# A change to a kernel

A Trainium2 kernel in raw Bass. Each change is traced through the code before it is run; then its result is given, and at the end why.

## The inputs

From the reference program:

~~~python
D_MODEL = 1024
BATCH = 1
SEQ = 256
DEPTH = 2
DEC_BATCH = 8
DEC_SEQ = 4
PAST_LEN = 2048
PAGE_SIZE = 128
N_META = 16
CONV_WIDTH = 31
D_CONV = D_MODEL
N_HEADS = D_MODEL // 64
QK_NOPE = 64
QK_ROPE = 32
V_HEAD = 64
KV_LORA = 4 * QK_NOPE
Q_LORA = D_MODEL // 2
ROPE_BASE = 10000.0
Q_BLOCK = 128
D_FF = 2816
N_EXPERTS = 8
TOP_K = 2
D_EXPERT = 7 * D_MODEL // 2
N_CONV_LAYERS = (DEPTH + 1) // 2
N_ATTN_LAYERS = DEPTH // 2
N_DENSE_LAYERS = (DEPTH + 1) // 2
N_MOE_LAYERS = DEPTH // 2
ALPHA = (2.0 * DEPTH) ** 0.25
BETA = (8.0 * DEPTH) ** -0.25
SM_SCALE = (QK_NOPE + QK_ROPE) ** -0.5
LN_EPS = 1e-5
RMS_EPS = 1e-6
kernel_name = 'conformer_mla_hybrid_decode_step'
~~~

The reference program's inputs, by name, type and shape:

~~~text
x_prompt: float32 [1, 256, 1024]
x_sample: float32 [8, 4, 1024]
state_conv: float32 [1, 8, 30, 1024]
cache_ckv: float32 [1, 160, 128, 256]
cache_krope: float32 [1, 160, 128, 32]
page_table: int32 [8, 16]
meta_tokens: float32 [16, 1024]
conv_w_in: float32 [1, 1024, 2048]
conv_b_in: float32 [1, 2048]
conv_w_dw: float32 [1, 31, 1024]
conv_b_dw: float32 [1, 1024]
conv_ln_g: float32 [1, 1024]
conv_ln_b: float32 [1, 1024]
conv_w_out: float32 [1, 1024, 1024]
mla_w_in: float32 [1, 1024, 800]
mla_g_q: float32 [1, 512]
mla_g_kv: float32 [1, 256]
mla_w_uq: float32 [1, 512, 16, 96]
mla_w_uk: float32 [1, 256, 16, 64]
mla_w_uv: float32 [1, 256, 16, 64]
mla_w_out: float32 [1, 16, 64, 1024]
ffn_w_gu: float32 [1, 1024, 5632]
ffn_w_down: float32 [1, 2816, 1024]
moe_w_router: float32 [1, 1024, 8]
moe_w_gu: float32 [1, 8, 1024, 7168]
moe_w_down: float32 [1, 8, 3584, 1024]
ln_g: float32 [2, 2, 1024]
ln_b: float32 [2, 2, 1024]
~~~

## The kernel

This version passes the check below. Parts that the changes do not touch are left out, as marked.

~~~python
from contextlib import ExitStack
import numpy as np
import concourse.bass as bass
from concourse import mybir
F32 = mybir.dt.float32
F32R = mybir.dt.float32r
I32 = mybir.dt.int32
ALU = mybir.AluOpType
ACT = mybir.ActivationFunctionType
AX = mybir.AxisListType.X
P = 128
D = 1024
DC = D // P
SEQ, N_META, DEC_B, DEC_T = 256, 16, 8, 4
T_P = SEQ + N_META
# ... lines 16 to 21 left out
HEADS, NOPE, ROPE, VH = 16, 64, 32, 64
# ... lines 23 to 26 left out
NEXP, DEXP = 8, 3584
# ... lines 28 to 34 left out
TAIL = T - TAIL0
QT = T_P - TAIL0
PE_TAPS = 15
DIAGS = 28
SLOTS = P
MAX_JOBS = 12
WIDE = 1024
STEPS = -(-DEXP // WIDE)
HALVES = [min(WIDE, DEXP - WIDE * s) // 512 for s in range(STEPS)]
JOB_UNITS = 6 * sum(HALVES)
RAW, SPLIT = 6, 3
# ... lines 46 to 52 left out
U_MOUT = U_UQ + 4
U_MOE = U_MOUT + 4
# ... lines 55 to 60 left out
    order, first = [], {}
    def add(kind, s):
        first[kind, s] = len(order)
        order.extend((kind, s, part) for part in range(2 * HALVES[s]))
# ... lines 65 to 75 left out
SILU_AFTER = {last_unit("gate", s): s for s in range(STEPS)}
HID_AFTER = {last_unit("up", s): s for s in range(STEPS)}
TURN_AFTER = {FIRST["gate", s + 1] + (1 if HALVES[s + 1] == 2 else 0): s for s in range(STEPS - 1)}
# ... lines 79 to 89 stand in the diff
        for key in pattern:
# ... lines 91 to 104 stand in the diff
    add("yy", {"y": ("down", x, d)})
    return seq
FIRST_SEQ = first_jobs_schedule()
FIRST_UNITS = [unit for unit in FIRST_SEQ if unit[0] in ("gate", "up", "down")]
assert len(FIRST_UNITS) == FIRST_JOBS * JOB_UNITS
GATES, UPS, DOWNS, TURNS = {}, {}, {}, {}
# ... lines 111 to 124 left out
SPLIT_NO = {k: i for i, k in enumerate(k for k, unit in enumerate(FIRST_UNITS) if unit[1] == "H")}
SPLIT_FIRST = len(SPLIT_NO)
# ... lines 127 to 136 stand in the diff
assert VEC_ROWS <= P
def rope_tables():
# ... lines 139 to 145 left out
def build(nc, x_prompt, x_sample, state_conv, cache_ckv, cache_krope, page_table, meta_tokens,
# ... lines 147 to 185 left out
    ones = cst("ones", [P, P])
    before = cst("before", [P, P])
# ... lines 188 to 202 left out
    gate = cv("gate", [P, 2, T])
# ... lines 204 to 207 left out
    xtok = cv("xtok", [P, 3, D])
# ... lines 209 to 279 left out
    xt = mo("xt", [P, 3, D])
# ... lines 281 to 304 left out
    jobf = mo("jobf", [P, MAX_JOBS + 2])
# ... lines 306 to 317 left out
    g_hi = me("g_hi", [P, DC, SLOTS], F32R)
    g_lo = me("g_lo", [P, DC, SLOTS], F32R)
# ... lines 320 to 322 left out
    xrow = me("xrow", [P, D])
    y_row = me("y_row", [P, D])
    gbc = me("gbc", [P, D])
# ... lines 326 to 332 stand in the diff
    lgT = sg[0:NEXP, 512:512 + T]
# ... lines 334 to 340 stand in the diff
    last_t = place("last_t", A0 + 5632, [P, 3, SLOTS])
    comb = place("comb", A0 + 7168, [P, 3 * P])
    zrow = place("zrow", A0 + 4 * ACTV + 1024, [P, D])
    y_tok = [xt[:, 0], xt[:, 1], xt[:, 2], half_p[:], sg_p[:], hh_p[:]]
    rows_in = nc.dram_tensor("rows_in", [(MAX_JOBS + 1) * SLOTS, D], F32, kind="Internal").ap()
    rows_out = nc.dram_tensor("rows_out", [(MAX_JOBS + 1) * SLOTS, D], F32, kind="Internal").ap()
    ps = ctx.enter_context(nc.psum_tensor("ps", [P, 8, 512], F32))
# ... lines 348 to 361 left out
    x_ld = sem("x_ld")
    hist_ld = sem("hist_ld")
    consts_made = sem("consts_made")
# ... lines 365 to 368 left out
    unit_used = sem("unit_used")
# ... lines 370 to 419 left out
    rt_dve = sem("rt_dve")
    rt_logits = sem("rt_logits")
    rt_act = sem("rt_act")
    rt_const = sem("rt_const")
# ... lines 424 to 426 left out
    f_gt, f_gh, f_gl, f_sm, f_sp, f_hm, f_hp, f_t, f_th, f_tl, f_ts, f_fl = [
# ... lines 428 to 432 left out
    y_st = sem("y_st")
    slots_ready = sem("slots_ready")
    rows_lo = sem("rows_lo")
    rows_sent = sem("rows_sent")
    rows_ld = sem("rows_ld")
# ... lines 438 to 493 left out
    def moe_slot_base(s):
        return 32 * len([u for u in range(U_MOE) if u % RAW == s])
# ... lines 496 to 502 stand in the diff
        if u == ROPE_U:
            o = out[:, 0:UNIT].rearrange("p (c a r b n) -> p c a r b n", c=8, a=2, r=4, b=2)
# ... lines 505 to 547 left out
    def first_raw_wait(engine, k):
        i = raw_place(k)
        if k >= SWITCH:
            engine.wait_ge(first_ready(k), moe_raw_target(k - SWITCH, 0))
        else:
            engine.wait_ge(first_ready(k), (moe_slot_base(i) if i < RAW else 0) + 16 * (k // F_RAW + 1))
    def wait_place_free(engine, k):
        q = last_in_place(k)
        engine.wait_ge(unit_used, U_MOE + (0 if q is None else q + 1))
# ... lines 557 to 564 left out
        return bass.AP(tensor=a.tensor, offset=a.offset, ap=[a.ap[0], [HIST + DEC_T, DEC_B], [1, DEC_T], [1, TAPS]])
    def tap_row(m):
        return w_dw[:, m].unsqueeze(1).unsqueeze(1).broadcast_to([P, DEC_B, DEC_T, TAPS])
    def page_of(engine, s, p):
        at = slice(s * PAGES + p, s * PAGES + p + 1) if isinstance(s, int) else bass.ds(s * PAGES + p, 1)
# ... lines 570 to 586 stand in the diff
        for b in range(2):
            sp.dma_start(hist[0:half, b], state_conv[0, 4 * b:4 * b + 4].rearrange("s t d -> (s t) d")).then_inc(hist_ld, 16)
        for u in range(2, U_GU):
            load(u)
        gu_v = f_gu.rearrange("(c p) (a j n) -> p c a j n", p=P, a=2, n=P)
        with sp.Fori(0, 3) as it:
            for r in range(6):
                u = U_GU + r
                sp.wait_ge(lo_done, it * 6 + (u - RAW + 1))
                v = slot(u, UNIT).rearrange("p (c a n) -> p c a n", c=8, a=2)
                for a in range(2):
                    sp.dma_start(v[:, :, a, :], gu_v[:, :, a, bass.ds(it * 6 + r, 1), :].rearrange("p c j n -> p c (j n)")
                                 ).then_inc(raw_ready[u % RAW], 16)
# ... lines 600 to 620 left out
        with sp.Fori(1, DEC_B // 2) as it:
            for b in range(2):
                numbers = page_numbers(it * 2 + b)
                sp.wait_ge(s_pv, it * 2 + (b - 1))
# ... lines 625 to 637 left out
            return src
        def fetch_unit(to, src, ready):
# ... lines 640 to 646 stand in the diff
            if k == 0:
                sp.wait_ge(lo_done, U_MOE)
            if k >= RAW:
                wait_place_free(sp, k)
# ... lines 651 to 657 stand in the diff
            e = sp.value_load(jobi[0:1, at], min_val=0, max_val=NEXP - 1)
            gate, down = gate_src(e), down_src(e)
            for k, (kind, s, part) in enumerate(ORDER):
                u = U_MOE + k
                if after_first and k < RAW:
                    wait_place_free(sp, len(FIRST_UNITS) + k)
                else:
                    sp.wait_ge(lo_done, j * JOB_UNITS + (SPLIT_FIRST + u - RAW + 1))
                fetch_unit(slot(u, UNIT), down(s, part) if kind == "down" else gate(kind, s, part), raw_ready[u % RAW])
# ... lines 667 to 675 stand in the diff
        sp.dma_start(y_prompt[0, P - N_META:2 * P - N_META], acc[:, 1]).then_inc(stores, 16)
        sp.wait_ge(fin_out, 3)
        sp.dma_start(y_prompt[0, 2 * P - N_META:SEQ], acc[0:QT, 2]).then_inc(stores, 16)
        sp.dma_start(y_sample.rearrange("b t d -> (b t) d"), acc[QT:TAIL, 2]).then_inc(stores, 16)
    @block.gpsimd
    def _(pool):
        nc.gpsimd.memset(ident[:], 1.0).then_inc(consts_made, 1)
        nc.gpsimd.memset(ones[:], 1.0).then_inc(consts_made, 1)
        nc.gpsimd.memset(before[:], 1.0).then_inc(consts_made, 1)
        nc.gpsimd.memset(u_p[:, :, 0:HIST], 0.0).then_inc(consts_made, 1)
        nc.gpsimd.memset(eps[:, 0:1], LN_EPS).then_inc(consts_made, 1)
        nc.gpsimd.memset(zrow[:], 0.0).then_inc(zrow_made, 1)
        nc.gpsimd.memset(eps[:, 1:2], RMS_EPS).then_inc(consts_made, 1)
        pool.wait_ge(consts_made, 6)
        nc.gpsimd.affine_select(out=ident[:], in_=ident[:], compare_op=ALU.is_equal, fill=0.0, base=0,
                                pattern=[[-1, P]], channel_multiplier=1).then_inc(consts_made, 1)
        nc.gpsimd.affine_select(out=before[:], in_=before[:], compare_op=ALU.is_gt, fill=0.0, base=0,
                                pattern=[[1, P]], channel_multiplier=-1).then_inc(consts_made, 1)
# ... lines 694 to 711 left out
        pool.wait_ge(unit_used, U_MOUT)
# ... lines 713 to 722 left out
        nc.gpsimd.memset(lt8[:], 1.0).then_inc(rt_const, 1)
        nc.gpsimd.memset(valid[:], 0.0).then_inc(rt_const, 1)
        nc.gpsimd.memset(lg[:], 0.0).then_inc(rt_const, 1)
        nc.gpsimd.iota(jobf[:], pattern=[[1, MAX_JOBS + 2]], base=0, channel_multiplier=0,
# ... lines 727 to 738 stand in the diff
        nc.gpsimd.memset(valid[0:TAIL, 2], 1.0).then_inc(rt_const, 1)
        pool.wait_ge(rt_act, 6)
        pool.wait_ge(y_st, ZERO_STORES * 16)
        pool.wait_ge(slots_ready, 1)
        for b, (t0, n) in enumerate(TB):
            for o in range(2):
                pool.indirect_dma_start(out=rows_in, out_offset=bass.IndirectOffsetOnAxis(ap=slot_i[0:n, 0, o, b:b + 1], axis=0),
# ... lines 746 to 752 stand in the diff
                       allow_small_or_imprecise_dtypes=True).then_inc(slot_made, 1)
        pool.wait_ge(f_st, 2 * FIRST_JOBS * 16)
# ... lines 755 to 761 left out
    def _(act):
        own = [0]
        def chain(ins):
            own[0] += 1
            ins.then_inc(act_own, 1)
            act.wait_ge(act_own, own[0])
        flat = [conv_b_in[0].rearrange("(r p) -> r p", p=P), ln_g.rearrange("a b (c p) -> (a b c) p", p=P),
# ... lines 769 to 774 stand in the diff
        act.dma_start(pages[:], page_table.rearrange("(o b) n -> o (b n)", o=1)).then_inc(const_ld, 16)
        def split(u, it=None, late=False):
# ... lines 777 to 779 left out
            act.wait_ge(raw_ready[u % RAW], raw_target(u) + (0 if it is None else it * 32))
            if u >= SPLIT:
                act.wait_ge(unit_used, extra + (u - SPLIT + 1))
# ... lines 783 to 786 left out
        for c in range(DC):
# ... lines 788 to 790 left out
            nc.scalar.activation(x_hi[:, c], ps[:, 4 + c % 4, 0:T], ACT.Copy).then_inc(xin_raw, 1)
        for u in range(AHEAD):
            split(u)
        act.dma_start(new_conv_s[0, :, 0:HIST - DEC_T], state_conv[0, :, DEC_T:HIST]).then_inc(stores, 16)
        def clear_rows(i):
# ... lines 796 to 802 stand in the diff
        def diagonals(m):
            for t in range(PE_TAPS):
                q = m * PE_TAPS + t
                if q >= DIAGS:
                    act.wait_ge(diag_used, q - DIAGS + 1)
                nc.scalar.activation(diag[:, q % DIAGS], ident[:], ACT.Copy, scale=w_dw[:, m, t:t + 1]).then_inc(diag_ready, 1)
        act.wait_ge(consts_made, 8)
        act.wait_ge(vec_ready, 1)
        act.wait_ge(taps_ready, 1)
        for m in range(8):
            split(U_CIN + m + AHEAD)
            act.wait_ge(unit_used, U_CIN + m + 1)
# ... lines 815 to 981 left out
        for i in range(4):
            at, of = tail_values(x_hi, i)
# ... lines 984 to 993 left out
        for i in range(6):
# ... lines 995 to 998 left out
            nc.scalar.activation(xt[0:n, b, 512 * hf:512 * hf + 512], ps[0:n, ROW_BANKS[i], :], ACT.Copy).then_inc(rt_act, 1)
        act.wait_ge(rt_dve, 1)
        nc.scalar.activation(tk[:, 3], tk[:, 2], ACT.Exp).then_inc(rt_act, 1)
        def y_out(j):
            act.wait_ge(unit_used, j * JOB_UNITS + (FIRST_JOBS * JOB_UNITS + U_MOE))
# ... lines 1004 to 1010 stand in the diff
        def split_moe(k, j):
            u = U_MOE + k
            act.wait_ge(raw_ready[u % RAW], moe_raw_target(RAW + k, j))
            act.wait_ge(unit_used, j * JOB_UNITS + (FIRST_JOBS * JOB_UNITS + u - SPLIT + 1))
            nc.scalar.activation(w_hi[:, u % SPLIT], raw[:, u % RAW], ACT.Copy).then_inc(hi_done, 1)
        def split_first(k):
            n = SPLIT_NO[k]
            first_raw_wait(act, k)
            act.wait_ge(unit_used, U_MOE + max([q + 1 for q in SPLIT_NO if SPLIT_NO[q] == n - F_SPLIT], default=0))
            nc.scalar.activation(w_hi[:, n % F_SPLIT], first_raw(k), ACT.Copy).then_inc(hi_done, 1)
# ... lines 1021 to 1028 stand in the diff
            gathered_upper(c)
            if c == 3:
                split_first(1)
        for k in range(len(FIRST_UNITS) + 1):
# ... lines 1033 to 1043 left out
            if e in GATES:
                x, s = GATES[e]
                act.wait_ge(unit_used, U_MOE + e + 1)
                if x == "H":
                    nc.scalar.activation(sg[:, 0:512], ps[:, 0, :], ACT.Silu)
# ... lines 1049 to 1063 stand in the diff
            if len(FIRST_UNITS) <= k + AHEAD < len(FIRST_UNITS) + AHEAD:
                split_moe(k + AHEAD - len(FIRST_UNITS), 0)
            if e in TURNS and e != ROWS_AFTER:
                x, s = TURNS[e]
                act.wait_ge(f_t, len([q for q in TURNS if q <= e]))
                if x == "H":
                    nc.scalar.activation(hT_hi[:, 0:4], ps[:, 2, :].rearrange("p (c s) -> p c s", s=SLOTS), ACT.Copy)
                    nc.scalar.activation(hT_x[:], ps[:, 3, 0:256].rearrange("p (c s) -> p c s", s=SLOTS), ACT.Copy).then_inc(f_th, 1)
# ... lines 1072 to 1074 left out
        def job(j, last=False):
            for k in range(JOB_UNITS):
# ... lines 1077 to 1087 left out
                if k - 1 in TURN_AFTER:
                    s = TURN_AFTER[k - 1]
                    act.wait_ge(m_hT, j * STEPS + (s + 1))
                    to, of = turned(s)
# ... lines 1092 to 1116 left out
    def _(v):
        V = nc.vector
        n_own = [0]
        def mark(ins):
            n_own[0] += 1
            ins.then_inc(dve, 1)
        def settle():
            v.wait_ge(dve, n_own[0])
        def chain(ins):
            mark(ins)
            settle()
# ... lines 1128 to 1423 left out
        def v_lower(s, b, g):
            v.wait_ge(s_vh, s * 4 + (g + 1))
            part = slice(4 * g, 4 * g + 4)
# ... lines 1427 to 1501 left out
        for i in range(4):
            v.wait_ge(ln_hi, DC * 3 + 4 + i + 1)
            at, of = tail_values(x_lo, i)
            V.tensor_tensor(at, of, tail_values(x_hi, i)[0].bitcast(F32), ALU.subtract).then_inc(x_split, 1)
# ... lines 1506 to 1512 left out
        def acc_start(b):
            n = TB[b][1]
            ins = V.tensor_scalar(acc[0:n, b], xt[0:n, b], ALPHA, None, ALU.mult)
            if b == 2:
                ins.then_inc(rt_dve, 1)
        def rows_lower_part(b):
# ... lines 1519 to 1525 stand in the diff
        mark(V.tensor_copy(lg[:, 0:2], ps[:, 4, 0:2 * NEXP].rearrange("p (b e) -> p b e", e=NEXP)))
        chain(V.tensor_copy(lg[0:TAIL, 2], ps[0:TAIL, 4, 2 * NEXP:3 * NEXP]))
# ... lines 1528 to 1544 left out
        V.tensor_tensor(tk[:, 2], tk[:, 1], tk[:, 0], ALU.subtract).then_inc(rt_dve, 1)
# ... lines 1546 to 1548 left out
        key, rank_e, heavy, light, sign, over, more, plain, dyn, first_row, limit_, shift = [ex[:, i] for i in range(12)]
        square, by_first, tokens = [P, NEXP, NEXP], [P, FIRST_JOBS, NEXP], [P, 3, NEXP]
        chain(V.scalar_tensor_tensor(out=key, in0=counts, scalar=float(NEXP), in1=eidx[:], op0=ALU.mult, op1=ALU.subtract))
        chain(V.tensor_tensor(cmp2[:], key.unsqueeze(1).broadcast_to(square), key.unsqueeze(2).broadcast_to(square), ALU.is_gt))
# ... lines 1553 to 1559 stand in the diff
        mark(V.scalar_tensor_tensor(out=over, in0=sign, scalar=-float(HALF), in1=counts, op0=ALU.mult, op1=ALU.add))
# ... lines 1561 to 1575 stand in the diff
        mark(V.tensor_tensor(keyt[:], position, key.unsqueeze(1).broadcast_to(tokens), ALU.is_ge))
        chain(V.scalar_tensor_tensor(out=first_row, in0=first_row, scalar=float(HALF), in1=dyn, op0=ALU.mult, op1=ALU.add))
        chain(V.tensor_tensor(shift, shift, first_row, ALU.subtract))
# ... lines 1579 to 1584 left out
        for b, (t0, n) in enumerate(TB):
            chain(V.tensor_scalar(picks[0:n, b], place_no[0:n], tk[0:n, 6, b:b + 1], None, ALU.is_equal))
            V.scalar_tensor_tensor(out=picks[0:n, b], in0=place_no[0:n], scalar=tk[0:n, 7, b:b + 1], in1=picks[0:n, b].bitcast(F32),
                                   op0=ALU.is_equal, op1=ALU.add).then_inc(rt_dve, 1)
        rows_lower_part(1)
        rows_lower_part(2)
        def job_table():
# ... lines 1592 to 1597 left out
            V.tensor_copy(jobi[:], jobf[:]).then_inc(table_ready, 1)
# ... lines 1599 to 1603 left out
        def rows_lower(n, bank):
            v.wait_ge(m_gh, n)
            V.tensor_tensor(g_lo[:], ps[:, bank:bank + 2, :].rearrange("p b (c s) -> p (b c) s", s=SLOTS), g_hi[:].bitcast(F32), ALU.subtract
                            ).then_inc(m_gl, 1)
# ... lines 1608 to 1616 stand in the diff
            V.tensor_tensor(w_lo[:, u % SPLIT], raw[:, u % RAW], w_hi[:, u % SPLIT].bitcast(F32), ALU.subtract).then_inc(lo_done, 1)
        def split_first(k):
            n = SPLIT_NO[k]
            v.wait_ge(hi_done, U_MOE + n + 1)
            V.tensor_tensor(w_lo[:, n % F_SPLIT], first_raw(k), w_hi[:, n % F_SPLIT].bitcast(F32), ALU.subtract).then_inc(lo_done, 1)
# ... lines 1622 to 1627 left out
        for k in range(len(FIRST_UNITS) + 1):
# ... lines 1629 to 1639 left out
            if e in UPS:
                x, s = UPS[e]
                v.wait_ge(unit_used, U_MOE + e + 1)
# ... lines 1643 to 1653 left out
            if e in TURNS and TURNS[e][0] == "H":
                v.wait_ge(f_th, TURN_N[TURNS[e]] + 1)
                V.tensor_tensor(hT_lo[:, 0:4], ps[:, 2, :].rearrange("p (c s) -> p c s", s=SLOTS), hT_hi[:, 0:4].bitcast(F32), ALU.subtract
                                ).then_inc(f_tl, 1)
# ... lines 1658 to 1664 stand in the diff
            chain(V.tensor_scalar(rows_f, pick_no, -1.0, minus_row[:, 0:1], ALU.min, ALU.subtract))
            mark(V.tensor_tensor(slot_of, pick_no[:, 0], pick_no[:, 1], ALU.max))
# ... lines 1667 to 1678 left out
        def job(j, last=False):
            for k in range(JOB_UNITS):
# ... lines 1681 to 1699 left out
                if k - 1 in TURN_AFTER:
                    s = TURN_AFTER[k - 1]
                    v.wait_ge(m_hTc, j * STEPS + (s + 1))
                    to, of = turned(s)
# ... lines 1704 to 1739 left out
    def _(pe):
# ... lines 1741 to 1744 left out
        def linear(u, g, nk, layout, xh, xl, it=None, first=True, last=True, free=True, chunks=None, arrive=False):
# ... lines 1746 to 1759 left out
            m.then_inc(unit_used, 1)
        def pairs(w):
# ... lines 1762 to 1769 stand in the diff
            for t0, n in TB:
                m = nc.tensor.transpose(ps[:, 4 + c % 4, t0:t0 + n], xtok[0:n, t0 // P, P * c:P * c + P], ident[0:n, 0:n])
            m.then_inc(xpose, 1)
        pe.wait_ge(tap_ld, 16)
        for c in range(DC):
            m = nc.tensor.transpose(ps[:, 3, TAPS * c:TAPS * c + TAPS], tap_rows[:, P * c:P * c + P], ident[0:TAPS, 0:TAPS])
# ... lines 1776 to 1781 stand in the diff
            for _ in range(n):
                nc.tensor.matmul(ps[:, bank, :], idle_w[:], idle_w[:].unsqueeze(1).broadcast_to([P, 4, P]), start=True, stop=True,
                                 skip_group_check=True)
# ... lines 1785 to 1793 left out
        def taps(m):
# ... lines 1795 to 1799 left out
            for t in range(PE_TAPS):
# ... lines 1801 to 1803 left out
                nc.tensor.matmul(ps[:, 6 + m % 2, 0:T_P], d, u_p[:, m, t:t + T_P], start=t == 0, stop=t == PE_TAPS - 1,
                                 skip_group_check=True).then_inc(diag_used, 1)
# ... lines 1806 to 1857 left out
        for c in range(DC):
            cs = slice(P * (c % 4), P * (c % 4) + P)
            nc.tensor.matmul(ps[HALF:HALF + HIST, 6 + c // 4, cs], u_p[:, c, T_P:T_P + HIST], ident[:], start=True, stop=True,
                             skip_group_check=True)
# ... lines 1862 to 1876 left out
        def down(i):
# ... lines 1878 to 1942 left out
        def tail_latents():
            for h in range(HEADS):
                a, r0 = h % 2, NOPE * (h % 2)
# ... lines 1946 to 1951 left out
        def scores(j):
# ... lines 1953 to 1963 left out
            for q0, n, c0 in ((0, P, 0), (P, 2 * P, P)):
                for a in range(2):
                    r0 = 32 * ((2 * j + a) % 4)
# ... lines 1967 to 1978 left out
        def turn(j):
# ... lines 1980 to 1988 left out
        def pv(j):
# ... lines 1990 to 1994 left out
            for a in range(2):
                h, r0, bank = 2 * j + a, VH * a, 6 + j % 2
# ... lines 1997 to 2051 left out
        def page_scores(s, b, g):
# ... lines 2053 to 2056 left out
            nc.tensor.matmul(ps[:, bank, q0:q0 + 4 * NQ], kr4[:, g % 2], qsr[b][:].rearrange("p a q -> p (a q)"), start=True, stop=False,
                             skip_group_check=True)
            for p in range(4):
                out = ps[:, bank, q0 + NQ * p:q0 + NQ * p + NQ]
                for c in range(RC):
                    m = nc.tensor.matmul(out, kt[:, g % 2, p, P * c:P * c + P], qs[b][:, c], start=False, stop=c == RC - 1,
                                         skip_group_check=True)
# ... lines 2064 to 2080 left out
        def turn_outputs(s):
# ... lines 2082 to 2084 left out
            nc.tensor.matmul(ps[:, 5, 2 * NQ:3 * NQ], o_sb[:, LORA:LORA + 1].broadcast_to([P, P]), fold[:], start=True, stop=True,
                             skip_group_check=True).then_inc(s_fin, 1)
# ... lines 2087 to 2118 left out
        for h in range(HEADS):
            r0 = VH * (h % 2)
# ... lines 2121 to 2159 left out
        def plain_pair(out, x, w, start, stop):
            for a in range(2):
                m = nc.tensor.matmul(out(a), x, w(a), start=start, stop=stop, skip_group_check=True)
            return m
# ... lines 2164 to 2194 left out
        def half_rows(bank, n):
            return lambda a: ps[HALF * a:HALF * a + HALF, bank, 0:n]
        def columns(w, c0, n):
            return lambda a: w[:, c0 + n * a:c0 + n * a + n]
# ... lines 2199 to 2210 left out
        def large_unit(k, kind, s, part):
            w = first_raw(k)
            first_raw_wait(pe, k)
            for q in range(2 if kind == "down" else 4):
                if kind == "down":
                    c = 2 * part + q
                    at = HALF * (c // 2)
                    plain_pair(half_rows(6, 512), hT_x[:, c % 2, at:at + HALF], columns(w, WIDE * q, 512),
                               s == 0 and c == 0, s == 2 * STEPS - 2 and c == 3)
                else:
# ... lines 2221 to 2227 stand in the diff
                wh, wl = w_hi[:, SPLIT_NO[k] % F_SPLIT, at], w_lo[:, SPLIT_NO[k] % F_SPLIT, at]
                if kind == "down":
# ... lines 2230 to 2235 left out
        def small_unit(k, kind, x, s, part):
            w, n = first_raw(k), wide(x, s)
            if kind == "down":
                for q in range(2):
                    c = 2 * part + q
                    at = HALF * (c // (2 * n))
                    m = plain_pair(half_rows(7, 512), hT_s[:, c % (2 * n), at:at + HALF], columns(w, WIDE * q, 512),
                                   s == 0 and c == 0, s == STEPS - 1 and c == 4 * n - 1)
# ... lines 2244 to 2250 stand in the diff
        for kind, x, s, part in FIRST_SEQ:
            if kind == "turn":
                turn_first(x, s)
                continue
            if kind == "rows":
                pe.wait_ge(rows_ld, 16)
# ... lines 2257 to 2260 left out
                    gather(c)
            if kind == "up" and part == 0 and k in TURNED_BEFORE:
                pe.wait_ge(f_tl, TURNED_BEFORE[k][0])
# ... lines 2264 to 2271 stand in the diff
                last_job = pe.value_load(jobi[0:1, MAX_JOBS + 1:MAX_JOBS + 2], min_val=NEXP - FIRST_JOBS - 1, max_val=MAX_JOBS - FIRST_JOBS - 1)
            if x == "H":
# ... lines 2274 to 2277 left out
            m.then_inc(unit_used, 1)
            k += 1
        def job(j, last=False):
            for k, (kind, s, part) in enumerate(ORDER):
# ... lines 2282 to 2285 left out
                if kind == "gate" and part == 0 and s >= 1:
                    pe.wait_ge(m_sg, j * STEPS + s)
                if kind == "up" and part == 0 and s >= 1:
                    pe.wait_ge(m_h, j * STEPS + s)
# ... lines 2290 to 2321 left out
                if k == NEXT_AFTER and not last:
                    pe.wait_ge(rows_ld, j * 16 + 32)
# ... lines 2324 to 2334 left out
        for b, (t0, n) in enumerate(TB):
            for h in range(2):
                if h == 1 and b == 0:
                    pe.wait_ge(last_dve, 1 + 3 + 1)
                m = nc.tensor.matmul(ps[0:n, COMB_BANKS[b] + h, :], comb[:, t0:t0 + n], y_row[:, 512 * h:512 * h + 512],
                                     start=True, stop=True, skip_group_check=True)
# ... lines 2341 to 2347 stand in the diff
        'ffn_w_gu', 'ffn_w_down', 'moe_w_router', 'moe_w_gu', 'moe_w_down', 'ln_g', 'ln_b']
_OUTS = [(1, SEQ, D), (DEC_B, DEC_T, D), (1, 1, HIST, D), (1, DEC_B, HIST, D), (1, 1, T_P, LORA), (1, 1, T_P, ROPE),
         (1, DEC_B, DEC_T, LORA), (1, DEC_B, DEC_T, ROPE)]
def kernel(**inputs):
# ... lines 2352 to 2356 left out
    for name, a in [(n, np.ascontiguousarray(inputs[n])) for n in _INS] + [("cos_t", cos_t), ("sin_t", sin_t)]:
        arrays["in_" + name] = a
        args.append(nc.dram_tensor("in_" + name, a.shape, mybir.dt.from_np(a.dtype), kind="ExternalInput").ap())
    for i, shape in enumerate(_OUTS):
        args.append(nc.dram_tensor(f"out_{i}", shape, F32, kind="ExternalOutput").ap())
# ... lines 2362 to 2364 left out
~~~

## The check

Each version is built for the chip and then run in the instruction-level simulator with its race detector on. The run must end, and the outputs must be finite and agree with the reference within bounds. A version can fail by a data race, a semaphore race, a deadlock, NaN or inf, wrong values, a read of memory that it has not written, or a refusal by the build. The simulator fills memory that was never written with NaN and refuses most reads of bytes that still belong to an earlier tile.

## Change 1, to the kernel above

~~~diff
--- before.py
+++ after.py
@@ -79,11 +79,17 @@
 TURN_AFTER[FIRST["down", STEPS - 2] + 1] = STEPS - 1
 NEXT_AFTER = last_unit("up", STEPS - 1)
 HALF = SLOTS // 2
-FIRST_JOBS = 3
+SMALL_AFTER = (2, 2, 1, 2, 2, 1, 2)
+FIRST_JOBS = 4
+SMALL = "ABC"
 def wide(x, s):
     return 1 if x == "H" else HALVES[s]
 def first_jobs_schedule():
-    small = [(x, d) for x in "AB" for d in range(STEPS)]
+    small = [(x, d) for x in SMALL for d in range(STEPS)]
+    phases, left_h, left_s = [], [("H", h) for h in range(2 * STEPS - 1)], list(small)
+    for n in SMALL_AFTER:
+        phases += [left_h.pop(0)] + [left_s.pop(0) for _ in range(n)]
+    assert not left_h and not left_s
     seq = []
     def add(pattern, stages):
         left = {key: [stage + (part,) for part in range(2 * wide(*stage[1:]))] for key, stage in stages.items()}
@@ -91,14 +97,17 @@
             if left.get(key):
                 seq.append(left[key].pop(0))
         assert not any(left.values())
-    for h in range(2 * STEPS - 1):
-        stages = {"g": ("gate", "H", h), "u": ("up", "H", h)}
-        if h:
-            stages["y"] = ("down",) + small[h - 1]
-        add("gygyuyuy", stages)
-        seq.append(("turn", "H", h, 0))
-        add("aaaadbbbbd", {"a": ("gate",) + small[h], "b": ("up",) + small[h], "d": ("down", "H", h)})
-        seq.append(("turn",) + small[h] + (0,))
+    for n, (x, d) in enumerate(phases[:-1]):
+        before = phases[n - 1] if n else None
+        if x == "H":
+            stages = {"g": ("gate", x, d), "u": ("up", x, d)}
+            if before:
+                stages["y"] = ("down",) + before
+            add("gygyuyuy", stages)
+        else:
+            add("aaaadbbbbd" if before[0] == "H" else "aayyaabbyybb", {"a": ("gate", x, d), "b": ("up", x, d),
+                                                                      "d" if before[0] == "H" else "y": ("down",) + before})
+        seq.append(("turn", x, d, 0))
     x, d = small[-1]
     add("aayybbyy", {"a": ("gate", x, d), "b": ("up", x, d), "y": ("down",) + small[-2]})
     seq += [("turn", x, d, 0), ("rows", x, d, 0)]
@@ -127,10 +136,12 @@
 SWITCH = len(FIRST_UNITS) - RAW
 F_RAW, F_SPLIT = 8, 2
 TABLE_AT = 8
-PLACES = 5 * HALF
-FLUSHED = {"A": 0, "H": 1, "B": 2}
-assert SWITCH % F_RAW == 0 and JOB_UNITS % RAW == 0 and SPLIT_FIRST % F_SPLIT == 0
-assert sorted(FLUSHED, key=lambda x: max(k for k, unit in DOWNS.items() if unit[0] == x)) == ["A", "H", "B"]
+PLACES = SLOTS + FIRST_JOBS * HALF
+FIRST_ROWS = SMALL + "H"
+LAST_DOWNS = {k: x for k, (x, s) in DOWNS.items() if s == (2 * STEPS - 2 if x == "H" else STEPS - 1)}
+FLUSHED = {x: i for i, x in enumerate(LAST_DOWNS.values())}
+FLUSH_BEFORE = {"B": "A", "C": "B"}
+assert SWITCH % RAW == 0 and JOB_UNITS % RAW == 0 and SPLIT_FIRST % F_SPLIT == 0
 VEC_N = [2 * DC, 4 * DC, 4 * DC, DC, DC, DC, QLORA // P, RC]
 VEC_AT = [(sum(VEC_N[:i]), n) for i, n in enumerate(VEC_N)]
 VEC_ROWS = sum(VEC_N)
@@ -326,7 +337,7 @@
     bbc = me("bbc", [P, D])
     sqt = place("sqt", A0, [P, D])
     gx = Region(A0 + ACTV + 24 * KB, Z0)
-    g_s = gx("g_s", [P, 3, DC, HALF])
+    g_s = gx("g_s", [P, FIRST_JOBS, DC, HALF])
     sgx = gx("sgx", [P, 256])
     hhx = gx("hhx", [P, 256])
     place_no = sg[:, 0:PLACES]
@@ -334,7 +345,7 @@
     GATHER_HI, GATHER_LO = (4, 6, 2), (5, 7, 3)
     COMB_BANKS = (0, 2, 6)
     ADD_AFTER = {12: (0,), 19: (1,), 25: (2,), JOB_UNITS - 2: (3, 4, 5)}
-    y_s = {x: xt[:, i, 0:512] for i, x in enumerate("ABH")}
+    y_s = {x: xt[:, i % 3, 512 * (i // 3):512 * (i // 3) + 512] for i, x in enumerate(FIRST_ROWS)}
     stat = place("stat", A0 + 4 * KB, [P, 3, 4])
     lastw = place("lastw", A0 + 4352, [P, 12, 3])
     slot_no = place("slot_no", A0 + 4608, [P, SLOTS])
@@ -496,7 +507,7 @@
     def moe_raw_target(k, j):
         u = U_MOE + k
         first = (u % RAW - U_MOE) % RAW
-        in_first = 16 * SWITCH // F_RAW
+        in_first = 16 * len([q for q in range(SWITCH) if q % F_RAW == u % RAW])
         return moe_slot_base(u % RAW) + in_first + 16 * ((k - first) // RAW + 1) + j * (16 * JOB_UNITS // RAW)
     ROPE_U = U_MIN + 3
     def split_copies(u, out, src):
@@ -570,17 +581,14 @@
         return engine.value_load(pages[0:1, at], min_val=0, max_val=cache_ckv.shape[1] - 1)
     @block.sync
     def _(sp):
-        xt = [(xtok[0:N_META, 0], meta_tokens), (xtok[N_META:P, 0], x_prompt[0, 0:P - N_META]),
-              (xtok[:, 1], x_prompt[0, P - N_META:2 * P - N_META]),
-              (xtok[0:QT, 2], x_prompt[0, 2 * P - N_META:SEQ]),
-              (xtok[QT:TAIL, 2], x_sample.rearrange("b t d -> (b t) d"))]
-        for o, i in xt:
-            sp.dma_start(o, i).then_inc(x_ld, 16)
+        sp.dma_start(xtok[N_META:P, 0], x_prompt[0, 0:P - N_META]).then_inc(x_ld, 16)
+        sp.dma_start(xtok[:, 1], x_prompt[0, P - N_META:2 * P - N_META]).then_inc(x_ld, 16)
         def load(u):
             if u >= RAW:
                 sp.wait_ge(lo_done, u - RAW + 1)
             for o, i in unit_loads(u):
                 sp.dma_start(o, i).then_inc(raw_ready[u % RAW], 16)
+        sp.wait_ge(x_ld, 5 * 16)
         load(0)
         load(1)
         half = HIST * 4
@@ -640,7 +648,7 @@
             sp.dma_start(to.rearrange("p (c n) -> p c n", n=512 if src.shape[-1] == 512 else WIDE), src).then_inc(ready, 16)
         sp.wait_ge(ranked, 1)
         gates, downs = {}, {}
-        for i, x in enumerate("HAB"):
+        for i, x in enumerate("H" + SMALL):
             e = sp.value_load(first_i[0:1, i:i + 1], min_val=0, max_val=NEXP - 1)
             gates[x], downs[x] = gate_src(e), down_src(e)
         for k, (kind, x, s, part) in enumerate(FIRST_UNITS):
@@ -651,7 +659,7 @@
             fetch_unit(first_raw(k), downs[x](s, part, x == "H") if kind == "down" else gates[x](kind, s, part, x == "H"), first_ready(k))
             if k == RAW + 4:
                 sp.wait_ge(rows_sent, 6 * 16)
-                sp.dma_start(xrow[:], rows_in[5 * HALF:7 * HALF]).then_inc(rows_ld, 16)
+                sp.dma_start(xrow[:], rows_in[PLACES:PLACES + SLOTS]).then_inc(rows_ld, 16)
         sp.wait_ge(table_ready, 1)
         n_jobs = sp.value_load(jobi[0:1, MAX_JOBS:MAX_JOBS + 1], min_val=NEXP - FIRST_JOBS, max_val=MAX_JOBS - FIRST_JOBS)
         def fetch_job(j, at, next_rows, after_first=False):
@@ -667,9 +675,9 @@
                 if k == RAW + 2:
                     sp.wait_ge(m_g, j + 1)
                     sp.dma_start(xrow[:], rows_in[next_rows]).then_inc(rows_ld, 16)
-        fetch_job(0, slice(0, 1), slice(7 * HALF, 7 * HALF + SLOTS), after_first=True)
+        fetch_job(0, slice(0, 1), slice(PLACES + SLOTS, PLACES + 2 * SLOTS), after_first=True)
         with sp.Fori(1, n_jobs) as j:
-            fetch_job(j, bass.ds(j, 1), bass.ds(j * SLOTS + 7 * HALF, SLOTS))
+            fetch_job(j, bass.ds(j, 1), bass.ds(j * SLOTS + (PLACES + SLOTS), SLOTS))
         sp.wait_ge(fin_out, 1)
         sp.dma_start(y_prompt[0, 0:P - N_META], acc[N_META:P, 0]).then_inc(stores, 16)
         sp.wait_ge(fin_out, 2)
@@ -727,12 +735,12 @@
                        allow_small_or_imprecise_dtypes=True).then_inc(rt_const, 1)
         nc.gpsimd.iota(eidx[:], pattern=[[1, NEXP]], base=0, channel_multiplier=0,
                        allow_small_or_imprecise_dtypes=True).then_inc(rt_const, 1)
-        for i, r in enumerate((0, NEXP - 2, NEXP - 1)):
+        for i, r in enumerate((0,) + tuple(range(NEXP - len(SMALL), NEXP))):
             nc.gpsimd.memset(pick[:, i:i + 1], float(r)).then_inc(rt_const, 1)
         pool.wait_ge(ln_scaled, DC * 4)
         nc.gpsimd.iota(place_no, pattern=[[1, PLACES]], base=0, channel_multiplier=0,
                        allow_small_or_imprecise_dtypes=True).then_inc(rt_const, 1)
-        pool.wait_ge(rt_const, 9)
+        pool.wait_ge(rt_const, 6 + FIRST_JOBS)
         nc.gpsimd.affine_select(out=lt8[:], in_=lt8[:], compare_op=ALU.is_gt, fill=0.0, base=0,
                                 pattern=[[1, NEXP], [-1, NEXP]], channel_multiplier=0).then_inc(rt_const, 1)
         nc.gpsimd.memset(valid[:, 0:2], 1.0).then_inc(rt_const, 1)
@@ -746,7 +754,7 @@
                                         in_=xt[0:n, b], in_offset=None).then_inc(rows_sent, 16)
         for x in FLUSHED:
             pool.wait_ge(f_fl, FLUSHED[x] + 1)
-            r0 = SLOTS + HALF * "ABH".index(x)
+            r0 = SLOTS + HALF * FIRST_ROWS.index(x)
             for a in range(2):
                 pool.dma_start(rows_out[r0:r0 + HALF, 512 * a:512 * a + 512], y_s[x][HALF * a:HALF * a + HALF]).then_inc(f_st, 16)
         nc.gpsimd.iota(slot_no[:], pattern=[[1, SLOTS]], base=0, channel_multiplier=0,
@@ -769,6 +777,9 @@
                 ln_b.rearrange("a b (c p) -> (a b c) p", p=P), conv_b_dw[0].rearrange("(r p) -> r p", p=P),
                 conv_ln_g[0].rearrange("(r p) -> r p", p=P), conv_ln_b[0].rearrange("(r p) -> r p", p=P),
                 mla_g_q[0].rearrange("(r p) -> r p", p=P), mla_g_kv[0].rearrange("(r p) -> r p", p=P)]
+        act.dma_start(xtok[0:N_META, 0], meta_tokens).then_inc(x_ld, 16)
+        act.dma_start(xtok[0:QT, 2], x_prompt[0, 2 * P - N_META:SEQ]).then_inc(x_ld, 16)
+        act.dma_start(xtok[QT:TAIL, 2], x_sample.rearrange("b t d -> (b t) d")).then_inc(x_ld, 16)
         act.dma_start(tap_rows, conv_w_dw[0]).then_inc(tap_ld, 16)
         for src, (r, n) in zip(flat, VEC_AT):
             act.dma_start(vrow[r:r + n], src).then_inc(vec_ld, 16)
@@ -796,7 +807,7 @@
             if i == 0:
                 act.wait_ge(zrow_made, 1)
             to = [rows_in[SLOTS * b:SLOTS * b + SLOTS] for b in range(MAX_JOBS + 1)]
-            to += [rows_out[SLOTS * b:SLOTS * b + SLOTS] for b in range(NEXP + 1, MAX_JOBS + 1)]
+            to += [rows_out[SLOTS * b:SLOTS * b + SLOTS] for b in range(NEXP - 1, MAX_JOBS + 1)]
             to += [rows_out[0:SLOTS], rows_out[(2 * NEXP - 1) * HALF:(2 * NEXP + 1) * HALF], rows_out[(2 * NEXP + 1) * HALF:(2 * NEXP + 2) * HALF]]
             for o in to[i::5]:
                 act.dma_start(o, zrow[0:o.shape[0]]).then_inc(y_st, 16)
@@ -1004,7 +1015,7 @@
             act.wait_ge(y_st, j * 16 + ZERO_STORES * 16)
             nc.scalar.activation(y_row[:], ps[:, 4:6, :].rearrange("p b n -> p (b n)"), ACT.Copy).then_inc(m_yc, 1)
             act.wait_ge(m_yc, j + 1)
-            act.dma_start(rows_out[bass.ds(j * SLOTS + 5 * HALF, SLOTS)], y_row[:]).then_inc(y_st, 16)
+            act.dma_start(rows_out[bass.ds(j * SLOTS + PLACES, SLOTS)], y_row[:]).then_inc(y_st, 16)
         def rows_upper(n, bank):
             act.wait_ge(m_g, n)
             nc.scalar.activation(g_hi[:], ps[:, bank:bank + 2, :].rearrange("p b (c s) -> p (b c) s", s=SLOTS), ACT.Copy).then_inc(m_gh, 1)
@@ -1021,8 +1032,8 @@
         def gathered_upper(c):
             act.wait_ge(f_gt, turned_upper_rows(c))
             of = ps[:, GATHER_HI[c % 3]]
-            nc.scalar.activation(g_hi[:, c], of[:, 3 * HALF:PLACES], ACT.Copy)
-            nc.scalar.activation(g_s[:, :, c], of[:, 0:3 * HALF].rearrange("p (x n) -> p x n", x=3), ACT.Copy).then_inc(f_gh, 1)
+            nc.scalar.activation(g_hi[:, c], of[:, FIRST_JOBS * HALF:PLACES], ACT.Copy)
+            nc.scalar.activation(g_s[:, :, c], of[:, 0:FIRST_JOBS * HALF].rearrange("p (x n) -> p x n", x=FIRST_JOBS), ACT.Copy).then_inc(f_gh, 1)
         act.wait_ge(lo_done, U_MOE)
         split_first(0)
         for c in range(DC):
@@ -1049,15 +1060,13 @@
                     nc.scalar.activation(sgx[:], ps[:, 1, 0:256], ACT.Silu).then_inc(f_sm, 1)
                 else:
                     nc.scalar.activation(sg_p[:, 0:narrow(s)], ps[:, 0, 0:narrow(s)], ACT.Silu).then_inc(f_sp, 1)
-            if e in DOWNS and DOWNS[e] in (("A", STEPS - 1), ("B", STEPS - 1)):
-                x, s = DOWNS[e]
-                act.wait_ge(rows_sent, 6 * 16)
-                act.wait_ge(rt_dve, 5)
+            if e in LAST_DOWNS:
+                x = LAST_DOWNS[e]
+                if FLUSHED[x] == 0:
+                    act.wait_ge(rows_sent, 6 * 16)
+                    act.wait_ge(rt_dve, 5)
                 act.wait_ge(unit_used, U_MOE + e + 1)
-                nc.scalar.activation(y_s[x], ps[:, 7, :], ACT.Copy).then_inc(f_fl, 1)
-            if e in DOWNS and DOWNS[e] == ("H", 2 * STEPS - 2):
-                act.wait_ge(unit_used, U_MOE + e + 1)
-                nc.scalar.activation(y_s["H"], ps[:, 6, :], ACT.Copy).then_inc(f_fl, 1)
+                nc.scalar.activation(y_s[x], ps[:, 6 if x == "H" else 7, :], ACT.Copy).then_inc(f_fl, 1)
             for ahead in (2, 3) if k == 0 else (3,):
                 if k + ahead in SPLIT_NO:
                     split_first(k + ahead)
@@ -1519,7 +1528,7 @@
             n = TB[b][1]
             v.wait_ge(rt_act, 2 * b + 2)
             V.tensor_tensor(xt_lo[0:n, b], xt[0:n, b], xt_hi[0:n, b].bitcast(F32), ALU.subtract).then_inc(rows_lo, 1)
-        v.wait_ge(rt_const, 12)
+        v.wait_ge(rt_const, 9 + FIRST_JOBS)
         v.wait_ge(rt_pe, 1)
         V.tensor_copy(lgT, ps[0:NEXP, 2, 0:T]).then_inc(rt_logits, 1)
         v.wait_ge(rt_pe, 3)
@@ -1553,7 +1562,7 @@
         chain(V.reduce_sum(rank_e, cmp2[:], AX))
         mark(V.tensor_tensor(picked[:], rank_e.unsqueeze(1).broadcast_to(by_first), pick[:].unsqueeze(2).broadcast_to(by_first), ALU.is_equal))
         mark(V.tensor_scalar(heavy, rank_e, 0.0, None, ALU.is_equal))
-        chain(V.tensor_scalar(light, rank_e, float(NEXP - 2), None, ALU.is_ge))
+        chain(V.tensor_scalar(light, rank_e, float(NEXP - len(SMALL)), None, ALU.is_ge))
         mark(V.tensor_tensor(picked[:], picked[:], eidx[:].unsqueeze(1).broadcast_to(by_first), ALU.mult))
         chain(V.tensor_tensor(sign, heavy, light, ALU.subtract))
         mark(V.reduce_sum(first_f[:], picked[:], AX))
@@ -1561,15 +1570,15 @@
         chain(V.tensor_scalar(plain, sign, 0.0, None, ALU.is_equal))
         V.tensor_copy(first_i[:], first_f[:]).then_inc(ranked, 1)
         mark(V.tensor_scalar(more, over, float(2 * SLOTS), None, ALU.is_gt))
-        mark(V.scalar_tensor_tensor(out=first_row, in0=rank_e, scalar=-float(NEXP - 2), in1=light, op0=ALU.add, op1=ALU.mult))
+        mark(V.scalar_tensor_tensor(out=first_row, in0=rank_e, scalar=-float(NEXP - len(SMALL)), in1=light, op0=ALU.add, op1=ALU.mult))
         chain(V.tensor_scalar(limit_, sign, float(HALF), float(SLOTS), ALU.mult, ALU.add))
         mark(V.scalar_tensor_tensor(out=jobs[:], in0=over, scalar=float(SLOTS), in1=more, op0=ALU.is_gt, op1=ALU.add))
-        mark(V.scalar_tensor_tensor(out=first_row, in0=heavy, scalar=2.0, in1=first_row, op0=ALU.mult, op1=ALU.add))
+        mark(V.scalar_tensor_tensor(out=first_row, in0=heavy, scalar=float(len(SMALL)), in1=first_row, op0=ALU.mult, op1=ALU.add))
         chain(V.scalar_tensor_tensor(out=key, in0=plain, scalar=float(4 * T), in1=limit_, op0=ALU.mult, op1=ALU.add))
         chain(V.tensor_tensor(jobs[:], jobs[:], plain, ALU.add))
         chain(V.tensor_tensor(cmp2[:], jobs[:].unsqueeze(1).broadcast_to(square), lt8[:], ALU.mult))
         chain(V.reduce_sum(starts[:], cmp2[:], AX))
-        chain(V.tensor_scalar(dyn, starts[:], float(SLOTS), float(FIRST_JOBS * SLOTS - HALF), ALU.mult, ALU.add))
+        chain(V.tensor_scalar(dyn, starts[:], float(SLOTS), float(PLACES), ALU.mult, ALU.add))
         mark(V.tensor_tensor(shift, dyn, limit_, ALU.subtract))
         chain(V.tensor_tensor(dyn, dyn, plain, ALU.mult))
         position = ps[:, 4, 0:3 * NEXP].rearrange("p (b e) -> p b e", b=3)
@@ -1608,9 +1617,9 @@
         def gathered_lower(c):
             v.wait_ge(f_gt, turned_lower_rows(c))
             of = ps[:, GATHER_LO[c % 3]]
-            V.tensor_copy(g_lo[:, c], of[:, 3 * HALF:PLACES])
+            V.tensor_copy(g_lo[:, c], of[:, FIRST_JOBS * HALF:PLACES])
             v.wait_ge(f_gh, c + 1)
-            V.tensor_tensor(g_s[:, :, c], of[:, 0:3 * HALF].rearrange("p (x n) -> p x n", x=3), g_s[:, :, c], ALU.add).then_inc(f_gl, 1)
+            V.tensor_tensor(g_s[:, :, c], of[:, 0:FIRST_JOBS * HALF].rearrange("p (x n) -> p x n", x=FIRST_JOBS), g_s[:, :, c], ALU.add).then_inc(f_gl, 1)
         def split_moe(k, j):
             u = U_MOE + k
             v.wait_ge(hi_done, j * JOB_UNITS + (SPLIT_FIRST + u + 1))
@@ -1658,7 +1667,7 @@
         minus_row, pick_no, pick_w, first_w, rows_f = [lastw[:, 0], lastw[:, 1:3], lastw[:, 3:5], lastw[:, 5:7], lastw[:, 7:9]]
         slot_of, slot_w = lastw[:, 9], lastw[:, 10]
         def last_places():
-            chain(V.tensor_scalar(minus_row[:, 0:1], jobf[:, MAX_JOBS:MAX_JOBS + 1], -float(SLOTS), -float(5 * HALF), ALU.mult, ALU.add))
+            chain(V.tensor_scalar(minus_row[:, 0:1], jobf[:, MAX_JOBS:MAX_JOBS + 1], -float(SLOTS), -float(PLACES), ALU.mult, ALU.add))
             chain(V.tensor_scalar(pick_no, tk[:, 6:8], minus_row[:, 0:1], float(SLOTS), ALU.add, ALU.add))
             mark(V.scalar_tensor_tensor(out=pick_w, in0=pick_no, scalar=0.0, in1=tk[:, 4:6], op0=ALU.is_ge, op1=ALU.mult))
             mark(V.scalar_tensor_tensor(out=first_w, in0=pick_no, scalar=0.0, in1=tk[:, 4:6], op0=ALU.is_lt, op1=ALU.mult))
@@ -1762,8 +1771,12 @@
             v = w.rearrange("p (c a n) -> p c a n", c=8, a=2)
             return lambda k, o: v[:, k, o, :]
         X = (lambda k: x_hi[:, k], lambda k: x_lo[:, k])
+        def warm(n):
+            for _ in range(n):
+                nc.tensor.matmul(ps[:, 0, :], ones[:], ones[:].unsqueeze(1).broadcast_to([P, 4, P]), start=True, stop=True, skip_group_check=True)
+        pe.wait_ge(consts_made, 8)
+        warm(3)
         pe.wait_ge(x_ld, 5 * 16)
-        pe.wait_ge(consts_made, 8)
         for c in range(DC):
             if c >= 4:
                 pe.wait_ge(xpose_free, c - 3)
@@ -1776,6 +1789,7 @@
         m.then_inc(taps_turned, 1)
         pe.wait_ge(vec_ld, 8 * 16)
         nc.tensor.transpose(ps[:, 2, 0:VEC_ROWS], vrow[0:VEC_ROWS], ident[0:VEC_ROWS, 0:VEC_ROWS]).then_inc(vec_turned, 1)
+        warm(4)
         def sum_up(bank, src, first, last):
             return nc.tensor.matmul(ps[:, bank, 0:T], ones[:], src, start=first, stop=last, skip_group_check=True)
         def idle(n, bank):
@@ -2221,7 +2235,7 @@
                     c = 4 * part + q
                     if kind == "gate" and s == 0:
                         pe.wait_ge(f_gl, c + 1)
-                    plain_pair(half_rows(1 if kind == "gate" else 3, 256), g_s[:, 2, c], columns(w, 512 * q, 256), c == 0, c == DC - 1)
+                    plain_pair(half_rows(1 if kind == "gate" else 3, 256), g_s[:, len(SMALL), c], columns(w, 512 * q, 256), c == 0, c == DC - 1)
             pe.wait_ge(lo_done, U_MOE + SPLIT_NO[k] + 1)
             for i in range(4):
                 at = slice(512 * i, 512 * i + 512)
@@ -2244,7 +2258,7 @@
             else:
                 for q in range(4 // n):
                     c = (4 // n) * part + q
-                    m = plain_pair(half_rows(0 if kind == "gate" else 2, 256 * n), g_s[:, "AB".index(x), c], columns(w, 512 * n * q, 256 * n),
+                    m = plain_pair(half_rows(0 if kind == "gate" else 2, 256 * n), g_s[:, SMALL.index(x), c], columns(w, 512 * n * q, 256 * n),
                                    c == 0, c == DC - 1)
             return m
         k = 0
@@ -2264,8 +2278,8 @@
                 pe.wait_ge(f_ts, TURNED_BEFORE[k][1])
             if kind == "down" and part == 0:
                 pe.wait_ge(f_tl if x == "H" else f_ts, TURN_N[x, s] + 1)
-            if kind == "down" and part == 0 and x == "B" and s == 0:
-                pe.wait_ge(f_fl, FLUSHED["A"] + 1)
+            if kind == "down" and part == 0 and s == 0 and x in FLUSH_BEFORE:
+                pe.wait_ge(f_fl, FLUSHED[FLUSH_BEFORE[x]] + 1)
             if k == TABLE_AT:
                 pe.wait_ge(table_ready, 1)
                 n_jobs = pe.value_load(jobi[0:1, MAX_JOBS:MAX_JOBS + 1], min_val=NEXP - FIRST_JOBS, max_val=MAX_JOBS - FIRST_JOBS)
@@ -2341,7 +2355,7 @@
             m.then_inc(last_pe, 1)
     ctx.close()
 STORES = 1 + 8 + 4
-ZERO_STORES = MAX_JOBS + 1 + MAX_JOBS - NEXP + 3
+ZERO_STORES = MAX_JOBS + 1 + MAX_JOBS - NEXP + 5
 _INS = ['x_prompt', 'x_sample', 'state_conv', 'cache_ckv', 'cache_krope', 'page_table', 'meta_tokens',
         'conv_w_in', 'conv_b_in', 'conv_w_dw', 'conv_b_dw', 'conv_ln_g', 'conv_ln_b', 'conv_w_out',
         'mla_w_in', 'mla_g_q', 'mla_g_kv', 'mla_w_uq', 'mla_w_uk', 'mla_w_uv', 'mla_w_out',
~~~

### Trace

1. Hunks in order.
- Schedule: `FIRST_JOBS` 3→4, `SMALL="ABC"`, new phase builder.
- Constants: `PLACES`, `FLUSHED`, `FLUSH_BEFORE`, the assert.
- `g_s` gains a fourth slice; `y_s` is remapped in `xt`.
- `moe_raw_target`: new `in_first` (`raw_ready`).
- SP: two of the five `x_ld` loads stay, plus `wait_ge(x_ld, 80)`; new row offsets in `rows_in`.
- Pool: `pick` gets 4 columns, `rt_const` counts, flush rows.
- ACT: three `x_ld` loads, `clear_rows` range, `y_out` offset, gather widths, flush block (`f_fl`, banks 6 and 7).
- DVE: `rt_const` wait, routing constants, gather widths, `last_places`.
- PE: `warm` into bank 0, `g_s` indices, the `f_fl` wait.
- `ZERO_STORES` +2.

2. Numbers. STEPS=4, HALVES=[2,2,2,1], JOB_UNITS=42, so 168 first units and SWITCH=162. 162%6=0 and 42%6=0. H has 7×6=42 units, which is even, so the assert holds. `SMALL_AFTER` has 7 entries summing to 12=3×4, so that assert holds too. PLACES=128+256=384, within a 512-column bank and below `lgT`, which starts at column 512 of `sg`.

3. Schedule patterns. The phases are H0 A0 A1 H1 A2 A3 H2 B0 H3 B1 B2 H4 B3 C0 H5 C1 H6 C2 C3. Does each pattern have enough letters?
- "gygyuyuy": g2, u2, y up to 4; sufficient.
- "aaaadbbbbd": C2 after H6 has 4, 4 and 2; sufficient.
- "aayyaabbyybb": a4, y4, b4. A1 uses all of them, A3 needs 2, 2 and 4, and C0 has y=down B3 with 2 parts.
- Tail: "aayybbyy" takes C3 (2, 2) and down C2 (4); `small[-2]` is C2, the preceding phase. "yy" is down C3.

Every down appears once: 168 units.

4. Small after small is the new ordering inside the loop. In "aayyaabbyybb", gate A1 writes bank 0 right after turn A0, and down A0 reads `hT_s` after `f_ts`. Does gate A1 overwrite bank 0 before `Silu` of A0 has read it? Turn A0 comes first on PE, and by the `f_sp`/`f_hp` naming it depends on the hidden product, which reads `sg_p`; the lines of `turn_first` are left out. Does up A1 (bank 2) meet the turn's evacuation? The printed `kind == "up" and part == 0 and k in TURNED_BEFORE` wait on `f_tl`/`f_ts` covers it; the table is left out. Is `hT_s` rewritten early? All "y" units of A0 precede turn A1 in PE order, and ACT's copy follows `f_t`. No conflict is shown in the printed lines.

5. Flushes. Unit order of the last downs: A3 (in H2), B3 (in C0), H6 (in C2), C3. FLUSHED is A0, B1, H2, C3, provided `DOWNS` holds one key per stage in ascending order; its construction is left out. Bank 7 reuse: down B0 (in H3) waits `f_fl>=1`, and A3's flush came earlier. Down C0 (in H5) waits `f_fl>=2`, with B3's down in phase C0 before it. There is no cycle on PE's side, since of PE's counts ACT's flush waits only for `unit_used` of earlier units. `rows_sent` and `rt_dve>=5` are waited at A, and ACT's later flushes come after those waits.

6. `y_s`. For "ABCH": A=`xt[:,0,0:512]`, B=`xt[:,1,0:512]`, C=`xt[:,2,0:512]`, H=`xt[:,0,512:1024]`. These are disjoint, and all are written after the `rows_sent>=96` wait that ends the scatter's reads of `xt`. Pool's r0 values are 128, 192, 256, 320, ending at 384=PLACES, where the store of `y_out(0)` starts. `f_st` waits 2×4×16=128, matching 8 DMAs.

7. Zero fills against other writers. The new range(7,13) covers rows 896–1663; the three extras are 0–127, 960–1087 and 1088–1151. The count is 13+6+3=22, and ZERO_STORES=13+4+5=22, so they agree. Do the DMAs overlap? Block 7 is rows 896–1023 and block 8 is 1024–1151. The unchanged extras 960–1087 and 1088–1151 now lie inside both. In the old version the range began at block 9, row 1152, and the extras ended exactly at 1152, disjoint by construction.

8. Ordering of those overlapping stores. List indices: 0–12 `rows_in`; 13 (block 7) to 18; 19 rows 0–127; 20 rows 960–1087; 21 rows 1088–1151. With `to[i::5]`, index 20 goes in `clear_rows(0)`, 21 in call 1, 13 in call 3, and 14 in call 4. The whole printed body of `clear_rows` has only `act.wait_ge(zrow_made, 1)` and no `y_st` wait. The printed `y_st` waits are Pool's before the scatter and `y_out`'s, both after all 22 stores. The Trainium skill, "DMA: Bandwidth & Descriptors", states that two DMAs on one queue are not ordered and that only the completion semaphore orders them. So index 20 and index 13 both write `rows_out` rows 960–1023 with no order. Likewise 20 and 14 share rows 1024–1087, and 21 and 14 share 1088–1151. The call sites of `clear_rows` are left out. The most direct intervening wait would be on `y_st`, whose stores share one counter. Both writes carry zeros, so the values are safe, but this is a write-write pair in DRAM with no happens-before, present on every schedule.

9. Coverage was the need: with at least 4 dynamic jobs, writes end at 384+512=896, so the zeros must start at 896. That is met, and no NaN comes from this place. `rows_in` reads: job j=7 prefetches 7×128+512=1408..1536, within 1664.

10. `raw_ready` targets. For k<162, q%8 gives 21 loads for slots 0 and 1 and 20 for the others; `in_first` counts by `u % RAW`, which matches `16*(k//F_RAW+1)` per place, for example k=161 → slot 1, 21 loads. `raw_place` and `last_in_place` are left out, and with SWITCH%8=2 they cannot be checked.

11. `rt_const`. Increments: 3 memsets, jobf, eidx, 4 picks, place_no = 10 = 6+4; then 3 more = 13 = 9+4. The old values, 9 and 12, agree with the same count. The declarations of `pick`, `first_i` and `picked` are left out.

12. `x_ld`. 2 SP loads and 3 ACT loads give 80. ACT's three are issued with no prior wait, so SP's new wait cannot deadlock. The destinations are disjoint partitions or blocks.

13. `warm`. The output is 512 columns of bank 0, with `ones` written before `consts_made>=8`; fp32 `ones` is already a matmul operand in `sum_up`. Nothing printed reads bank 0 at that point. The transposes use banks 4–7, 3 and 2, and later bank-0 matmuls follow in PE order.

14. Routing. Light ranks 5, 6, 7 give first_row 0, 1, 2 and heavy gives 3, matching `g_s[:, len(SMALL)]`. H's extra 128 columns are 256–384. The old `dyn` base was 384−64=320=old PLACES, so the new 384 is consistent. `g_s` grows by 8×64×4=2 KiB in `gx`; the region total cannot be formed.

15. Weighing. Counts, schedule and routing close on the printed lines. The zero fill does not: the widened range overlaps two retained extras, giving unordered DMA writes to `rows_out` rows 960–1151, issued early in the run and on every schedule. A pass is possible if the detector lets same-queue DMA writes to DRAM through, and the left-out schedule tables carry a smaller, later risk. The forecast is a data race on `rows_out`.

Verdict before the run: it fails with a data race (chance of passing: 35 in 100).

### Result

The version failed with a data race.

~~~text
RaceCondition: Single-core race (core 0)
WRITE(rows_out) without proper synchronization with prior op WRITE(rows_out) that updates y_st to 80, but this WRITE only waited on y_st >= 0. Both are SDMA packets (numbered per (queue, engine) ring, over the whole run, in the order their producers registered them): prior is packets on HWDGE queue of Activation (qActDynamicHW) engines 0,1,2,3,4,5,6,7,8,9,10,11,12,13,14,15 (#18 on engine 0); current is packets on HWDGE queue of Activation (qActDynamicHW) engines 0,1,2,3,4,5,6,7,8,9,10,11,12,13,14,15 (#30 on engine 0): the two DMAs spray these bytes over their engines differently (or the simula [cut]
Prior Instruction I-4595 : ACT DMACopy out=[dt.float32@rows_out_set+983040:[[1024, 128], [1, 1024]]] in=[dt.float32@zrow_193_set:[[1024, 128], [1, 1024]]] queue=qActDynamicHW mode=Copy oob_is_err=True cce_op=AluOpType.bypass single_packet=False ant_dge_precooked=True  update:S[y_st]+=16
Current Instruction I-4715 : ACT DMACopy out=[dt.float32@rows_out_set+917504:[[1024, 128], [1, 1024]]] in=[dt.float32@zrow_193_set:[[1024, 128], [1, 1024]]] queue=qActDynamicHW mode=Copy oob_is_err=True cce_op=AluOpType.bypass single_packet=False ant_dge_precooked=True  update:S[y_st]+=16
~~~

## Trying a fix

Step 8 found it: the prior write, offset 983040, is row 960 (list index 20, y_st to 80); the current one, 917504, is row 896 (index 13). Blocks 7 and 8 already cover both upper extras, so those go, and ZERO_STORES must fall to 20.

~~~diff
--- before.py
+++ after.py
@@ -809,5 +809,5 @@
             to = [rows_in[SLOTS * b:SLOTS * b + SLOTS] for b in range(MAX_JOBS + 1)]
             to += [rows_out[SLOTS * b:SLOTS * b + SLOTS] for b in range(NEXP - 1, MAX_JOBS + 1)]
-            to += [rows_out[0:SLOTS], rows_out[(2 * NEXP - 1) * HALF:(2 * NEXP + 1) * HALF], rows_out[(2 * NEXP + 1) * HALF:(2 * NEXP + 2) * HALF]]
+            to += [rows_out[0:SLOTS]]
             for o in to[i::5]:
                 act.dma_start(o, zrow[0:o.shape[0]]).then_inc(y_st, 16)
@@ -2356,5 +2356,5 @@
     ctx.close()
 STORES = 1 + 8 + 4
-ZERO_STORES = MAX_JOBS + 1 + MAX_JOBS - NEXP + 5
+ZERO_STORES = MAX_JOBS + 1 + MAX_JOBS - NEXP + 3
 _INS = ['x_prompt', 'x_sample', 'state_conv', 'cache_ckv', 'cache_krope', 'page_table', 'meta_tokens',
         'conv_w_in', 'conv_b_in', 'conv_w_dw', 'conv_b_dw', 'conv_ln_g', 'conv_ln_b', 'conv_w_out',
~~~

The zero stores now cover rows 0 to 127 and 896 to 1663 of rows_out once each, and 13 + 6 + 1 = 20 matches ZERO_STORES. With at least four dynamic jobs the results reach row 896, so no gap opens. The y_st waits printed follow the constant. The race stopped the run early, so a later fault in the left-out turn tables or raw places may still show; the printed counts make a pass more likely. Chance of passing: 77 in 100.

The patched version passed the check.

The run confirms that 20 disjoint zero stores pass the check and that no later fault stands behind the race in the simulator; the patched version was not run on a chip. The patch cures the fault by removing the overlap, adds no wait and gives up nothing of the change: rows 0 to 127 and 896 to 1663 are each still zeroed, once.

## Why change 1 failed

The deciding rule is from the Trainium skill, "DMA: Bandwidth & Descriptors": a shared queue does not order two DMAs' writes, only the completion semaphore does. Before the change the fills needed no order, because no two of them named the same row of `rows_out`. Both stores copy `zrow`, and `y_out` waits for all `ZERO_STORES` before writing, so their values agree in either order; not run on a chip.

The trace in hindsight. The forecast was right. Step 8 decided it, naming the pair of stores that the message reports. Step 7's "now lie inside both" holds only of the two blocks taken together: rows 960–1087 lie half in block 7 and half in block 8, and rows 1088–1151 lie in block 8 only; step 8 has this correctly. The message settles the doubts of steps 8 and 15: no `y_st` wait intervenes, and the detector reports these same-queue writes, noting that the two DMAs spray the shared bytes over their engines differently. The overlaps 20/14 and 21/14 were not reported, and the patched version lacks them. Steps 4, 5, 10, 11 and 14 rested on left-out lines, and step 13 on no printed reader of bank 0. The patched version keeps that code, which clears it in the simulator only.

To carry over. When a change widens a range of fill DMAs, list the row span of every store in the list, retained extras included, and check that any two are disjoint or that a wait for the first one's full completion stands before the second is issued. A matching semaphore count and a shared queue do not order overlapping writes.
